# Convolution and pooling mixer followed by top-2 routed expert feed-forward

A Trainium2 kernel in raw Bass, and a series of changes to it. Each change is traced through the code, then its result is given.

The kernel mixes 1056 token rows through a gated convolution, a windowed pooling and a short convolution, projects and normalises them, and then sends each row through two of sixteen experts. Rows are handled in `NT` = 9 blocks; expert rows are gathered from `x1_dram` tile by tile, multiplied, and written to `y_dram`. Each expert's weights arrive as six raw units: sync loads them, the activation engine writes a high part (`hi_unit`, counted by `unit_hi`), and the vector or pool engine writes the remainder (`lo_unit`, counted by `unit_lo_most` or `unit_lo_rest`). TensorE multiplies high and low parts separately into PSUM. Every order between engines is an explicit semaphore wait on a running count, so each count must stand for the item that its waiter computes.

## The inputs

The reference program's inputs, by name, type and shape:

~~~text
x_prompt: float32 [1, 1024, 1024]
x_sample: float32 [8, 4, 1024]
state_conv_a: float32 [1, 8, 30, 384]
state_pool_b: float32 [1, 8, 15, 256]
state_conv_c: float32 [1, 8, 2, 384]
w_in: float32 [1, 1024, 2176]
b_in: float32 [1, 2176]
conv_a_w: float32 [1, 31, 384]
conv_a_b: float32 [1, 384]
ln_a_g: float32 [1, 384]
ln_a_b: float32 [1, 384]
w_pool: float32 [1, 4, 64, 64]
pool_scale: float32 [1, 256]
conv_c_w: float32 [1, 3, 384]
w_out: float32 [1, 1024, 1024]
b_out: float32 [1, 1024]
ln1_g: float32 [1, 1024]
ln1_b: float32 [1, 1024]
w_router_group: float32 [1, 1024, 4]
b_router_group: float32 [1, 4]
w_router_expert: float32 [1, 1024, 16]
b_router_expert: float32 [1, 16]
w_gate: float32 [1, 16, 1024, 512]
w_up: float32 [1, 16, 1024, 512]
w_down: float32 [1, 16, 512, 1024]
ln2_g: float32 [1, 1024]
ln2_b: float32 [1, 1024]
~~~

## The kernel

This version passes the check below. Parts that the changes do not touch are left out, as marked.

~~~python
from contextlib import ExitStack
import concourse.bass as bass
from concourse import mybir
F32 = mybir.dt.float32
F32R = mybir.dt.float32r
BF16 = mybir.dt.bfloat16
I32 = mybir.dt.int32
U32 = mybir.dt.uint32
ALU = mybir.AluOpType
ACT = mybir.ActivationFunctionType
AX = mybir.AxisListType.X
ds = bass.ds
P = 128
D = 1024
SEQ, DECB, DECT = 1024, 8, 4
NS = DECB * DECT
TOK = SEQ + NS
KD = D // P
NT = (TOK + P - 1) // P
GRP = TOK // 3
LASTP = SEQ - 2 * GRP
WA, WB, WC = 384, 256, 384
CA, CB, CC = WA // P, WB // P, WC // P
D_IN = 2 * WA + WB + 3 * WC
NCH = D_IN // P
TAPS, HA = 31, 30
HB = 15
HC = 2
NG, EPG = 4, 4
NE = NG * EPG
F = 512
KF = F // P
EPS = 1e-5
ALPHA = 2.0 ** 0.25
MAXT = (2 * TOK + NE * (P - 1)) // P
NTAB = MAXT + 2
YT = MAXT + 1
BLK_VAL, BLK_GATE, BLK_U, BLK_BG, BLK_CG, BLK_H = 0, CA, 2 * CA, 2 * CA + CB, 2 * CA + CB + CC, 2 * CA + CB + 2 * CC
ORDER = ([b for c in range(CA) for b in (BLK_VAL + c, BLK_GATE + c)] + [BLK_U, BLK_U + 1]
         + [b for c in range(CC) for b in (BLK_CG + c, BLK_H + c)] + [BLK_BG + c for c in range(CC)])
LA, LAS = HA + SEQ, HA + DECT
EXTA = CA * (LA + DECB * LAS)
LB, LBS = HB + SEQ, HB + DECT
LC, LCS = HC + SEQ, HC + DECT
OFF_B = 2 * 2 * D
OFF_C = OFF_B + CB * (LB + DECB * LBS)
OFF_STAGE = OFF_C + CC * (LC + DECB * LCS)
OFF_BC = 4 * 2 * D
RAWW = OFF_BC + 3 * D
class Tally:
    def __init__(self, sem):
        self.sem, self.n = sem, 0
    def __call__(self, ins, by=1):
        ins.then_inc(self.sem, by)
        self.n = self.n + by
        return self.n
def build(nc, x_prompt, x_sample, st_a, st_b, st_c, w_in, b_in, conv_a_w, conv_a_b, ln_a_g, ln_a_b,
          w_pool, pool_scale, conv_c_w, w_out, b_out, ln1_g, ln1_b, w_rg, b_rg, w_re, b_re,
          w_gate, w_up, w_down, ln2_g, ln2_b, y_p, y_s, na_p, na_s, nb_p, nb_s, nc_p, nc_s):
    x1_dram = nc.dram_tensor("x1_rows", (TOK, D), F32).ap()
    y_dram = nc.dram_tensor("expert_rows", (YT * P, D), F32).ap()
    xp, xs = x_prompt[0], x_sample.rearrange("b t d -> (b t) d")
    yp, ys = y_p[0], y_s.rearrange("b t d -> (b t) d")
    with ExitStack() as ctx:
        def sb(name, shape, dt):
            return ctx.enter_context(nc.sbuf_tensor(name, shape, dt))
        sems = {}
        def S(name):
            if name not in sems:
                sems[name] = ctx.enter_context(nc.semaphore(name))
            return sems[name]
        BIG = sb("BIG", [P, 2 * KD * TOK], F32R)
        WD = sb("WD", [P, 2 * KF * D], F32R)
        TH = sb("TH", [P, 3 * D], F32R)
        RAW = sb("RAW", [P, RAWW], F32)
        MIX = sb("MIX", [P, KD * TOK], F32)
        F2 = sb("F2", [P, 4 * TOK], F32)
        C = sb("C", [P, 912], F32)
        TRI = sb("TRI", [P, 2, P], BF16)
        NTI = sb("NTI", [P, 2 * NE + 1], I32)
        PS = ctx.enter_context(nc.psum_tensor("PS", [P, 8, 512], F32))
        col = [0]
        def const(n):
            a = col[0]
            col[0] += n
            assert col[0] <= 912
            return C[:, a:a + n]
# ... lines 88 to 94 left out
        def pcol(block):
            return pcB[:, block:block + 1] if isinstance(block, int) else pcB[:, ds(block, 1)]
        COL_CB, COL_G, COL_B, COL_PS, COL_CW = NCH, NCH + 3, NCH + 6, NCH + 9, NCH + 11
# ... lines 98 to 104 left out
        def ext(off, chunks, length, slen):
            a = RAW[:, off:off + chunks * length].rearrange("p (c t) -> p c t", c=chunks)
            o = off + chunks * length
            b = RAW[:, o:o + chunks * DECB * slen].rearrange("p (c b t) -> p c b t", c=chunks, b=DECB)
            return a, b
# ... lines 110 to 123 left out
        def mx(n):
            a = moff[0]
            moff[0] += n
            assert moff[0] <= KD * TOK
            return MIX[:, a:a + n]
        def bank(b, n=512, rows=P):
            return PS[0:rows, b, 0:n]
        def rows_of(i):
            return P if i < NT - 1 else TOK - (NT - 1) * P
        rc = rcnt.rearrange("p (c t) -> p c t", c=CB)
        L = wpool[:, 0:NT * 20].rearrange("p (i c) -> p i c", i=NT)
# ... lines 135 to 146 left out
        OHB = mx(2 * NT * NE).rearrange("p (k i e) -> p k i e", k=2, i=NT)
# ... lines 148 to 177 left out
        PER_A, PER_B = P // LAS, P // LBS
# ... lines 179 to 190 left out
        MB = {name: 6 + j % 2 for j, (name, _, _) in enumerate(jobs)}
        def misc_ready(eng, name):
            eng.wait_ge(S("misc_done"), job_no[name] + 1)
        def taps(eng, c, n, w_of, bias, P_, S_, out, sem, base):
            for j in range(n):
                parts = [(out[:, ds(c, 1), h * 512:(h + 1) * 512],
# ... lines 197 to 199 left out
                for h, (o, a) in enumerate(parts):
# ... lines 201 to 204 left out
                    else:
                        eng.wait_ge(sem, base + 3 * (j - 1) + h + 1)
                        ins = eng.scalar_tensor_tensor(o, a, w_of(j), o, ALU.mult, ALU.add)
                    ins.then_inc(sem, 1)
        N_U, N_C, N_BG = 2 * CA, 2 * CA + CB, 2 * CA + CB + 2 * CC
        LO_MOST, LO_REST = (0, 2, 3, 4), (1, 5)
        POOL_SCALES = (1, 4)
        DVE_SCALES = tuple(i for i in range(NT) if i not in POOL_SCALES)
        def lo_sem(u):
            return S("unit_lo_most" if u in LO_MOST else "unit_lo_rest")
        def wait_lo(eng, e, u):
            units = LO_MOST if u in LO_MOST else LO_REST
            eng.wait_ge(lo_sem(u), len(units) * e + units.index(u) + 1)
        def lo_unit(eng, e, u):
            h, l = unit_parts(u)
            eng.wait_ge(S("unit_hi"), 6 * e + u + 1)
            eng.tensor_tensor(l, unit_raw(u), h.bitcast(F32), ALU.subtract).then_inc(lo_sem(u), 1)
        def unit_parts(u):
            if u < 4:
                return wo[:, 0, 2 * u:2 * u + 2, :], wo[:, 1, 2 * u:2 * u + 2, :]
            return wd[:, 0, 2 * (u - 4):2 * (u - 3), :], wd[:, 1, 2 * (u - 4):2 * (u - 3), :]
        def unit_raw(u):
            return unit[u].rearrange("p (k n) -> p k n", k=2)
        def first_last(eng, e):
            return [eng.value_load(NTI[0:1, ds(e + h * NE, 1)], min_val=0, max_val=MAXT - 1) for h in range(2)]
        def expert_tiles(eng, tile):
            eng.wait_ge(S("counts_ready"), 3)
            def one(e, splits):
                first, last = first_last(eng, e)
                with eng.If(first < last):
                    with eng.Fori(first, last) as t:
                        tile(t, e, False)
                tile(last, e, splits)
# ... lines 238 to 240 left out
        def load_unit(sp, e, u):
            if u < 4:
                for h, w in enumerate((w_gate, w_up)):
                    src = w[0, ds(e, 1)].rearrange("a (p k) f -> p (a k) f", p=P)[:, 2 * u:2 * u + 2, :]
                    sp.dma_start(unit_raw(u)[:, :, h * F:(h + 1) * F], src).then_inc(S(f"unit_raw{u}"), 16)
            else:
                v = u - 4
                src = w_down[0, ds(e, 1), v * 2 * P:(v + 1) * 2 * P, :].rearrange("a (k p) n -> p (a k) n", p=P)
                sp.dma_start(unit_raw(u), src).then_inc(S(f"unit_raw{u}"), 16)
        def mix_lo(eng, i):
            M = rows_of(i)
            eng.wait_ge(S("mix_hi"), i + 1)
            eng.tensor_tensor(mhl[:, i % 2, 1, :, 0:M], mix[:, :, i * P:i * P + M],
                               mhl[:, i % 2, 0, :, 0:M].bitcast(F32), ALU.subtract).then_inc(S("mix_lo"), 1)
        def wo_lo(eng, u):
            eng.wait_ge(S("wo_hi"), u + 1)
            eng.tensor_tensor(unit_parts(u)[1], unit_raw(u), unit_parts(u)[0].bitcast(F32), ALU.subtract
                              ).then_inc(S("wo_lo"), 1)
        block = ctx.enter_context(nc.Block())
        @block.sync
        def _(sp):
            def load_x(i):
                sp.dma_start(xrow[i][0:rows_of(i)], xs if i == NT - 1 else xp[i * P:(i + 1) * P, :]
                             ).then_inc(S(f"x_rows{i}"), 16)
            def load_w(n, q, block_):
                src = w_in[0, :, ds(block_ * P, P)].rearrange("(k p) m -> p k m", p=P)
                sp.dma_start(wraw[q].rearrange("p (k m) -> p k m", k=KD), src).then_inc(S(f"win_raw{q}"), 16)
# ... lines 268 to 286 left out
            def win_pair(n, b0, b1):
                for q, b in enumerate((b0, b1)):
                    sp.wait_ge(S("win_lo"), n + q - 1)
                    load_w(n + q, q, b)
# ... lines 291 to 302 left out
            def load_wo(u):
                sp.dma_start(unit_raw(u), w_out[0, u * 2 * P:(u + 1) * 2 * P, :].rearrange("(k p) n -> p k n", p=P)
                             ).then_inc(S(f"wo_raw{u}"), 16)
            def load_t(i):
                sp.dma_start(trow[(i + 2) % 3][0:rows_of(i)], xs if i == NT - 1 else xp[i * P:(i + 1) * P, :]
                             ).then_inc(S(f"x_again{i % 3}"), 16)
            sp.wait_ge(S("state_out_bc"), 4)
# ... lines 310 to 336 left out
            for i in range(NT):
                sp.wait_ge(S("x1_ready"), i + 1)
                M = rows_of(i)
                sp.dma_start(x1_dram[i * P:i * P + M, :], trow[(i + 2) % 3][0:M]).then_inc(S("x1_stored"), 16)
                if i + 3 < NT:
                    sp.wait_ge(S("x1_stored"), 16 * (i + 1))
                    sp.wait_ge(S("x1_turned"), i + 1)
                    load_t(i + 3)
                if i == 0:
                    for u in range(4):
                        sp.wait_ge(S("wo_lo"), u + 1)
                        load_unit(sp, 0, u)
            sp.wait_ge(S("mix_lo"), NT)
            for u in (4, 5):
                load_unit(sp, 0, u)
            def load_expert(e):
                for u in range(6):
                    wait_lo(sp, e - 1, u)
                    load_unit(sp, e, u)
            load_expert(1)
            sp.wait_ge(S("counts_ready"), 3)
            sp.wait_ge(S("x1_stored"), 16 * NT)
            _first, last = first_last(sp, NE - 1)
            with sp.Fori(last + 1, YT) as t:
                sp.dma_start(y_dram[ds(t * P, P), :], x1_dram[0:P, :]).then_inc(S("rest_filled"), 16)
            with sp.Fori(2, NE) as e:
                load_expert(e)
            for u in range(6):
                wait_lo(sp, NE - 1, u)
            for i in range(NT):
                M = rows_of(i)
                sp.dma_start(x1c[i][0:M], x1_dram[i * P:i * P + M, :]).then_inc(S(f"x1_back{i}"), 16)
            sp.dma_start(bc_g2, ln2_g[0:1, :].to_broadcast((P, D))).then_inc(S("ln2_rows"), 16)
            sp.dma_start(bc_b2, ln2_b[0:1, :].to_broadcast((P, D))).then_inc(S("ln2_rows"), 16)
            for i in range(NT):
                sp.wait_ge(S("out_ready"), i + 1)
                sp.dma_start(ys if i == NT - 1 else yp[i * P:(i + 1) * P, :], x1c[i][0:rows_of(i)]
                             ).then_inc(S("stored"), 16)
            sp.wait_ge(S("stored"), 16 * NT)
        @block.gpsimd
        def _(pool):
            own = Tally(S("pool_setup"))
            def then(ins):
                pool.wait_ge(own.sem, own(ins))
            own(pool.memset(ident, 0.0))
            own(pool.memset(ones, 1.0))
# ... lines 383 to 387 left out
            own(pool.iota(tpos, [[1, HB + 1]], base=1, channel_multiplier=0, allow_small_or_imprecise_dtypes=True))
            pool.wait_ge(own.sem, own.n)
            pool.affine_select(out=ident, in_=ident, compare_op=ALU.not_equal, fill=1.0, base=0,
                               pattern=[[-1, P]], channel_multiplier=1).then_inc(S("ident_ready"), 1)
            pool.affine_select(out=TRI[:, 0, :], in_=TRI[:, 0, :], compare_op=ALU.is_gt, fill=0.0, base=0,
                               pattern=[[1, P]], channel_multiplier=-1).then_inc(S("ident_ready"), 1)
            def win_lo(n, q):
                pool.wait_ge(S("win_hi"), n + 1)
                pool.tensor_tensor(win[:, q, 1], wraw[q].rearrange("p (k m) -> p k m", k=KD),
                                   win[:, q, 0].bitcast(F32), ALU.subtract).then_inc(S("win_lo"), 1)
            def gate_mul(m, n, P_, S_, c, hist):
                pool.wait_ge(S("projected"), n)
# ... lines 400 to 416 left out
            pool.dma_start(brt[:, NG:], b_re[0:1, :].to_broadcast((P, NE))).then_inc(S("router_in"), 16)
            with pool.Fori(0, CA) as c:
                win_lo(2 * c + 2, 0)
                gate_mul(c, 2 * c + 2, aP, aS, c, HA)
# ... lines 421 to 423 left out
            def window_sum(c, i):
                lo, step = 2 ** (i + 1) - 1, 2 ** i
                a = bP[:, c] if i == 0 else t[(i - 1) % 2]
                b = bS[:, c] if i == 0 else u[(i - 1) % 2]
                if i > 0:
                    pool.wait_ge(sums.sem, sums.n)
                sums(pool.tensor_tensor(t[i % 2][:, lo:LB], a[:, lo:LB], a[:, lo - step:LB - step], ALU.add))
                sums(pool.tensor_tensor(u[i % 2][:, :, lo:LBS], b[:, :, lo:LBS], b[:, :, lo - step:LBS - step],
                                        ALU.add))
            def minus_token(c):
                pool.wait_ge(sums.sem, sums.n)
                m = mix[:, CA + c]
                for h in range(2):
# ... lines 437 to 442 left out
                pool.wait_ge(S("window_scaled"), c + 1)
                pool.tensor_tensor(m[:, 0:SEQ], m[:, 0:SEQ], bP[:, c, HB:], ALU.subtract).then_inc(S("pooled"), 1)
                ms = m[:, SEQ:].rearrange("p (b t) -> p b t", b=DECB)
                pool.tensor_tensor(ms, ms, bS[:, c, :, HB:], ALU.subtract).then_inc(S("pooled"), 1)
            def short_conv(c):
                o, p1, p2 = prods[c]
                pool.wait_ge(S("tap_products"), c + 1)
                pool.tensor_tensor(o, o, p1, ALU.add).then_inc(S("short_conv"), 1)
                pool.wait_ge(S("short_conv"), 2 * c + 1)
                pool.tensor_tensor(o, o, p2, ALU.add).then_inc(S("short_conv"), 1)
# ... lines 453 to 483 left out
            for i in range(NT - 1):
                M = rows_of(i)
                r = trow[(i + 2) % 3][0:M]
                if i + 2 < NT:
                    mix_lo(pool, i + 2)
                else:
                    pool.wait_ge(S("mix_lo"), NT)
                    for dst, n, base, step, mult in ((ig, P, 0, 1, 0), (it, NTAB, 0, 1, 0), (tokid[:, 0:NT], NT, 0, P, 0),
# ... lines 492 to 494 left out
                pool.wait_ge(S("x1_normed"), i + 1)
                pool.tensor_tensor(r, r, bc_g1[0:M], ALU.mult).then_inc(S("x1_scaled"), 1)
                pool.wait_ge(S("x1_scaled"), i + 1)
                pool.tensor_tensor(r, r, bc_b1[0:M], ALU.add).then_inc(S("x1_ready"), 1)
            pool.memset(carrier[:, 0:1], 0.0).then_inc(S("y_free"), 1)
            pool.memset(carrier[:, 1:2], 0.0).then_inc(S("y_copied"), 1)
            def gather(t):
                pool.tensor_copy(idxc, table[:, ds(t, 1)]).then_inc(S("index_copied"), 1)
                pool.wait_ge(S("index_copied"), t + 1)
                pool.tensor_tensor(carrier[:, 0:1], epsc, epsc, ALU.add)
                pool.indirect_dma_start(xg, None, x1_dram, bass.IndirectOffsetOnAxis(ap=idxc, axis=0)
                                        ).then_inc(S("rows_in"), 16)
            for u in (0, 2, 3, 4):
                lo_unit(pool, 0, u)
            pool.wait_ge(S("table_ready"), 1)
            pool.wait_ge(S("x1_stored"), 16 * NT)
            gather(0)
            pool.wait_ge(S("unit_lo_rest"), 1)
            lo_unit(pool, 0, 5)
            pool.wait_ge(S("xe_turned"), 1)
            gather(1)
            def tile(t, e, last):
                if last:
                    lo_unit(pool, e + 1, LO_REST[0])
                pool.wait_ge(S("xe_turned"), t + 2)
                gather(t + 2)
                pool.wait_ge(S("y_copied"), t + 2)
                pool.dma_start(y_dram[ds(t * P, P), :], yrow).then_inc(S("y_stored"), 16)
                if last:
                    lo_unit(pool, e + 1, LO_REST[1])
                pool.wait_ge(S("y_stored"), 16 * t + 16)
                pool.tensor_tensor(carrier[:, 1:2], epsc, epsc, ALU.add).then_inc(S("y_free"), 1)
# ... lines 527 to 531 left out
            pool.wait_ge(S("y_stored"), 16 * last + 16)
            pool.wait_ge(S("rows_in"), 16 * last + 48)
            pool.tensor_tensor(carrier[:, 2:3], epsc, epsc, ALU.add)
            def gather_y(i):
                M = rows_of(i)
# ... lines 537 to 545 left out
            for i in range(NT):
                M = rows_of(i)
                for n in (4, 5) if i == 0 else (i + 5,):
                    if n < NT:
                        gather_y(n)
                if i in POOL_SCALES:
                    pool.wait_ge(S("out_normed"), i + 1)
                    pool.tensor_tensor(x1c[i][0:M], x1c[i][0:M], bc_g2[0:M], ALU.mult).then_inc(S("out_scaled_pool"), 1)
                    pool.wait_ge(S("out_scaled_pool"), POOL_SCALES.index(i) + 1)
                else:
                    pool.wait_ge(S("out_scaled"), DVE_SCALES.index(i) + 1)
                pool.tensor_tensor(x1c[i][0:M], x1c[i][0:M], bc_b2[0:M], ALU.add).then_inc(S("out_ready"), 1)
        @block.scalar
        def _(act):
            def win_hi(n, q):
                act.wait_ge(S(f"win_raw{q}"), 16 * ((n - q) // 2 + 1) if isinstance(n, int) else (n - q) * 8 + 16)
                act.activation(win[:, q, 0], wraw[q].rearrange("p (k m) -> p k m", k=KD), ACT.Copy
                               ).then_inc(S("win_hi"), 1)
            win_hi(0, 0)
            def x_hi(i, q, M):
                act.wait_ge(S("x_turned"), i + 1)
                for h in range(2):
                    act.activation(xT[:, 0, 4 * h:4 * h + 4, ds(i * P, M)],
                                   bank(2 * q + h).rearrange("p (k m) -> p k m", k=4)[:, :, 0:M], ACT.Copy
                                   ).then_inc(S("x_hi"), 1)
            with act.Fori(0, 2) as i:
# ... lines 572 to 583 left out
            def to_ext(n, q, col_, P_, S_, c, hist, func=ACT.Identity):
                evacuate(n, q, col_, func,
                         lambda a, m: P_[:, ds(c, 1), hist + a:hist + a + m].rearrange("p a t -> p (a t)"),
                         S_[:, ds(c, 1), :, hist:hist + DECT].rearrange("p a b t -> p (a b) t"))
            def to_gs(n, q, col_, func):
                evacuate(n, q, col_, func, lambda a, m: gs[:, a:a + m],
                         gs[:, SEQ:].rearrange("p (b t) -> p b t", b=DECB))
# ... lines 591 to 604 left out
            def window_scale(c):
                act.wait_ge(S("window_sums"), 4 if c == 0 else 12)
                m = mix[:, CA + c]
                for h in range(2):
# ... lines 609 to 626 left out
            for c in range(CC):
# ... lines 628 to 635 left out
                if c == 1:
                    window_scale(1)
            def state_out(name, dst, rows, n, sem):
                misc_ready(act, name)
                act.activation(dst[0:rows], bank(MB[name], n, rows), ACT.Copy).then_inc(S(sem), 1)
            for j in range(3):
                state_out(f"a{j}", out_a[:, j, :], min(PER_A, DECB - PER_A * j) * LAS, WA, "state_out_a")
# ... lines 643 to 657 left out
            def square(g):
                act.wait_ge(S("centred"), 3 * (g + 1))
                if g > 0:
                    misc_ready(act, f"v{g - 1}")
                act.activation(squares, mix[:, 0:CA, g * GRP:(g + 1) * GRP], ACT.Square).then_inc(S("squared"), 1)
# ... lines 663 to 666 left out
            def deviation(g):
                misc_ready(act, f"v{g}")
                act.activation(stdev[g], bank(MB[f"v{g}"], GRP), ACT.Sqrt, bias=epsc, scale=1.0 / WA
                               ).then_inc(S("stdev_a"), 1)
# ... lines 671 to 677 left out
            def swish(g):
                for c in range(CA):
                    act.wait_ge(S("ln_a_norm"), 3 * g + c + 1)
                    m = mix[:, c, g * GRP:(g + 1) * GRP]
                    act.activation(m, m, ACT.Silu, bias=pcol(COL_B + c), scale=pcol(COL_G + c)
                                   ).then_inc(S("swished"), 1)
            def wo_hi(u):
                act.wait_ge(S("xT_used" if u < 3 else "multiplied"), u + 1 if u < 3 else NCH)
                act.wait_ge(S(f"wo_raw{u}"), 16)
                act.activation(unit_parts(u)[0], unit_raw(u), ACT.Copy).then_inc(S("wo_hi"), 1)
            def mix_hi(i):
                M = rows_of(i)
                act.activation(mhl[:, i % 2, 0, :, 0:M], mix[:, :, i * P:i * P + M], ACT.Copy).then_inc(S("mix_hi"), 1)
            swish(0)
            wo_hi(0)
# ... lines 693 to 702 left out
            def turn_copy(i):
                M = rows_of(i)
                act.wait_ge(S("x1_turned"), i + 1)
                act.wait_ge(S("routed"), i)
                act.activation(x1T[:, :, 0:M], PS[:, 4:6, :].rearrange("p b (k m) -> p (b k) m", k=4)[:, :, 0:M],
                               ACT.Copy).then_inc(S("x1T_ready"), 1)
            def hi_unit(e, u):
                h, _l = unit_parts(u)
                act.wait_ge(S(f"unit_raw{u}"), (32 if u < 4 else 16) * (e + 1))
                act.activation(h, unit_raw(u), ACT.Copy).then_inc(S("unit_hi"), 1)
            for i in range(NT):
                M = rows_of(i)
# ... lines 715 to 732 left out
            turn_copy(NT - 1)
            hi_unit(0, 3)
            act.wait_ge(S("logits_less"), 1)
            act.activation(g36[4], g36[3], ACT.Exp).then_inc(S("exps"), 1)
            act.wait_ge(S("logits_less"), 2)
            act.activation(g9[5], g9[4], ACT.Exp).then_inc(S("exps"), 1)
            for u in (4, 5):
                hi_unit(0, u)
            def xe_hi(t):
                act.wait_ge(S("xe_turned"), t + 1)
                act.activation(xe[:, 0], PS[:, 2:4, :].rearrange("p b (k m) -> p (b k) m", k=4), ACT.Copy
                               ).then_inc(S("xe_hi"), 1)
            for h, sem in enumerate(("half_turned", "xe_turned")):
                act.wait_ge(S(sem), 1)
                act.activation(xe[:, 0, 4 * h:4 * h + 4], bank(2 + h).rearrange("p (k m) -> p k m", k=4), ACT.Copy
                               ).then_inc(S("half_hi" if h == 0 else "xe_hi"), 1)
            def tile(t, e, last):
                act.wait_ge(S("first_half"), t + 1)
                act.activation(hid[:, 0:256], bank(0)[:, 0:256], ACT.Silu).then_inc(S("silu_done"), 1)
                act.wait_ge(S("hid_turned"), 2 * t + 1)
                act.activation(he[:, 0, 0:2, :], bank(4)[:, 0:256].rearrange("p (k m) -> p k m", k=2), ACT.Copy
                               ).then_inc(S("he_hi"), 1)
                if last:
                    for u in (0, 1):
                        act.wait_ge(S("unit_used"), 6 * t + u + 1)
                        hi_unit(e + 1, u)
                act.wait_ge(S("unit_used"), 6 * t + 4)
                act.activation(hid[:, 256:512], bank(1)[:, 0:256], ACT.Silu).then_inc(S("silu_done"), 1)
                xe_hi(t + 1)
                act.wait_ge(S("hid_turned"), 2 * t + 2)
                act.activation(he[:, 0, 2:4, :], bank(4)[:, 256:512].rearrange("p (k m) -> p k m", k=2), ACT.Copy
                               ).then_inc(S("he_hi"), 1)
                if last:
                    for u in (2, 3):
                        hi_unit(e + 1, u)
                act.wait_ge(S("unit_used"), 6 * t + 6)
                act.wait_ge(S("y_free"), t + 1)
                act.activation(yrow, PS[:, 5:7, :].rearrange("p b n -> p (b n)"), ACT.Copy).then_inc(S("y_copied"), 1)
                if last:
                    for u in (4, 5):
                        hi_unit(e + 1, u)
            expert_tiles(act, tile)
            def diagonals(i):
                for c in range(2):
                    act.activation(diag[:, i % 2, c], ident, ACT.Copy, scale=wgt[:, c, i:i + 1]
                                   ).then_inc(S("diag_made"), 1)
            diagonals(0)
            diagonals(1)
            for i in range(NT):
                M = rows_of(i)
                act.wait_ge(S(f"x1_back{i}"), 16)
                act.activation(x1c[i][0:M], x1c[i][0:M], ACT.Copy, scale=ALPHA).then_inc(S("x1_alpha"), 1)
            for i in range(NT):
                M = rows_of(i)
# ... lines 787 to 795 left out
        def _(dve):
            own = Tally(S("dve_setup"))
            for c in range(CB):
                for h in range(2):
                    w = 2.0 ** (2 * c + h + 1)
                    own(dve.memset(winv[64 * h:64 * h + 64, c:c + 1], 1.0 / w))
                    own(dve.memset(wmin[64 * h:64 * h + 64, c:c + 1], w))
            dve.wait_ge(own.sem, own.n)
            dve.wait_ge(S("ident_ready"), 2)
            for c in range(CB):
                own(dve.tensor_scalar(rc[:, c], tpos, wmin[:, c:c + 1], None, ALU.min))
            dve.wait_ge(own.sem, own.n)
            dve.reciprocal(rcnt, rcnt).then_inc(S("rcnt_ready"), 1)
            def x_lo(i, q, M):
# ... lines 810 to 831 left out
            def conv_a(c):
                dve.wait_ge(S("gate_mul"), 2 * (c + 1))
                taps(dve, c, TAPS, lambda j: pcA[:, ds(j * CA + c, 1)], pcol(COL_CB + c), aP, aS, mix,
                     S("conv_taps"), 3 * TAPS * c)
# ... lines 836 to 868 left out
            dve.wait_ge(S("ln1_rows"), 48)
            def stats(i, r, sem):
                q, M = i % 2, rows_of(i)
                for h in range(2):
                    dve.bn_stats(bn[q][0:M, h], r[:, h * 512:(h + 1) * 512]).then_inc(S("bn_steps" + sem), 1)
                dve.wait_ge(S("bn_steps" + sem), 2 * (i + 1))
                dve.bn_aggr(mv[q][0:M], bn[q][0:M].rearrange("p h s -> p (h s)")).then_inc(S("stats" + sem), 1)
            def scales(i, sem):
                q, M = i % 2, rows_of(i)
                dve.wait_ge(S("stdev" + sem), i + 1)
                dve.reciprocal(rstd[q][0:M], sd[q][0:M]).then_inc(S("norm" + sem), 1)
                dve.wait_ge(S("norm" + sem), 2 * i + 1)
                dve.scalar_tensor_tensor(nmr[q][0:M], mv[q][0:M, 0:1], -1.0, rstd[q][0:M], ALU.mult, ALU.mult
                                         ).then_inc(S("norm" + sem), 1)
            def logits(i):
                M = rows_of(i)
                dve.wait_ge(S("routed"), i + 1)
                dve.tensor_tensor(L[0:M, i, :], bank(6, NG + NE, M), brt[0:M], ALU.add).then_inc(S("logits"), 1)
            for i in range(NT):
                M = rows_of(i)
# ... lines 889 to 894 left out
                    dve.tensor_tensor(r[:, h * 512:(h + 1) * 512], bank(2 * (i % 2) + h, rows=M),
                                      r[:, h * 512:(h + 1) * 512], ALU.add).then_inc(S("out_taken"), 1)
                dve.wait_ge(S("out_taken"), 2 * (i + 1))
                if i >= 2:
                    dve.wait_ge(S("x1_normed"), i - 1)
                stats(i, r, "1")
                scales(i, "1")
                if i > 1:
                    logits(i - 2)
            dve.wait_ge(S("x1_normed"), NT)
            dve.wait_ge(S("x1_scaled"), NT - 1)
            dve.tensor_tensor(r, r, bc_g1[0:M], ALU.mult).then_inc(S("x1_scaled"), 1)
            logits(NT - 2)
            dve.wait_ge(S("x1_scaled"), NT)
            dve.wait_ge(S("x1_ready"), NT - 1)
            dve.tensor_tensor(r, r, bc_b1[0:M], ALU.add).then_inc(S("x1_ready"), 1)
            lo_unit(dve, 0, 1)
            logits(NT - 1)
            step = Tally(S("route_steps"))
            def do(ins):
                dve.wait_ge(step.sem, step(ins))
            def over(a, n):
                return a.rearrange("p (i o) -> p i o", o=1).to_broadcast((P, NT, n))
            def last4(a):
                return a.rearrange("p (o c) -> p o c", o=1).to_broadcast((P, NT, NG))
            dve.wait_ge(S("logits"), NT)
            dve.wait_ge(S("logits_cleared"), 1)
            dve.wait_ge(S("route_consts"), 5)
            G, E = L[:, :, 0:NG], L[:, :, NG:]
            def first_max(v, top, eq, ohv, m):
                do(dve.tensor_reduce(top, v, AX, ALU.max))
                do(dve.tensor_tensor(eq, v, over(top, NG), ALU.is_equal))
                do(dve.tensor_tensor(eq, eq, last4(dsc), ALU.mult))
                do(dve.tensor_reduce(m, eq, AX, ALU.max))
                do(dve.tensor_tensor(ohv, last4(dsc), over(m, NG), ALU.is_equal))
            gmax, gsum, gp, v1, dv, ex, v2, m9, w1, rs = g9
            eq, ohg, oh1, gd, ge, esel, oh2, esel2 = g36
            first_max(G, gmax, eq, ohg, m9)
            dve.tensor_tensor(gd, G, over(gmax, NG), ALU.subtract).then_inc(S("logits_less"), 1)
            do(dve.tensor_tensor(prod, E.rearrange("p i (g j) -> p i g j", g=NG),
                                 ohg.rearrange("p i (g o) -> p i g o", o=1).to_broadcast((P, NT, NG, EPG)), ALU.mult))
# ... lines 936 to 938 left out
            first_max(esel2, v2, eq, oh2, m9)
            dve.tensor_tensor(dv, v2, v1, ALU.subtract).then_inc(S("logits_less"), 1)
            for OH, oh in ((OH1, oh1), (OH2, oh2)):
                do(dve.tensor_tensor(OH, ohg.rearrange("p i (g o) -> p i g o", o=1).to_broadcast((P, NT, NG, EPG)),
# ... lines 943 to 953 left out
            do(dve.tensor_tensor_scan(inc, ones[:, 0:NE], ntf, 0.0, ALU.mult, ALU.add))
            do(dve.tensor_tensor(exc, inc, ntf, ALU.subtract))
            dve.tensor_copy(NTI[:, 0:NE], exc).then_inc(S("counts_ready"), 1)
            dve.tensor_scalar(NTI[:, NE:2 * NE], inc, -1.0, None, ALU.add).then_inc(S("counts_ready"), 1)
# ... lines 958 to 987 left out
            do(dve.reciprocal(gp, gsum))
            do(dve.tensor_scalar(rs, ex, 1.0, None, ALU.add))
            do(dve.reciprocal(rs, rs))
            do(dve.tensor_tensor(wgt[:, 0], rs, gp, ALU.mult))
            do(dve.tensor_tensor(wgt[:, 1], wgt[:, 0], ex, ALU.mult))
            dve.wait_ge(S("table_sum"), 1)
            do(dve.tensor_copy(tabf, bank(6, 2 * NTAB)))
            dve.tensor_tensor(table, tabf[:, 0:NTAB], tabf[:, NTAB:], ALU.add).then_inc(S("table_ready"), 1)
            def xe_lo(t):
                dve.wait_ge(S("xe_hi"), t + 1)
                dve.tensor_tensor(xe[:, 1], PS[:, 2:4, :].rearrange("p b (k m) -> p (b k) m", k=4),
                                  xe[:, 0].bitcast(F32), ALU.subtract).then_inc(S("xe_lo"), 1)
            for h, sem in enumerate(("half_hi", "xe_hi")):
                dve.wait_ge(S(sem), 1)
                ins = dve.tensor_tensor(xe[:, 1, 4 * h:4 * h + 4], bank(2 + h).rearrange("p (k m) -> p k m", k=4),
                                        xe[:, 0, 4 * h:4 * h + 4].bitcast(F32), ALU.subtract)
            ins.then_inc(S("xe_lo"), 1)
            def tile(t, e, last):
                def hidden(h):
                    dve.wait_ge(S("silu_done"), 2 * t + h + 1)
                    v = hid[:, h * 256:(h + 1) * 256]
                    dve.tensor_tensor(v, v, bank(h)[:, 256:512], ALU.mult).then_inc(S("hidden"), 1)
                def he_lo(h):
                    dve.wait_ge(S("he_hi"), 2 * t + h + 1)
                    dve.tensor_tensor(he[:, 1, 2 * h:2 * h + 2, :],
                                      bank(4)[:, h * 256:(h + 1) * 256].rearrange("p (k m) -> p k m", k=2),
                                      he[:, 0, 2 * h:2 * h + 2, :].bitcast(F32), ALU.subtract).then_inc(S("he_lo"), 1)
                hidden(0)
                he_lo(0)
                if last:
                    lo_unit(dve, e + 1, 0)
                hidden(1)
                he_lo(1)
                xe_lo(t + 1)
                if last:
                    for u in (2, 3, 4):
                        lo_unit(dve, e + 1, u)
            expert_tiles(dve, tile)
            dve.memset(carrier[:, 3:4], 0.0).then_inc(S("tiles_left"), 1)
            dve.wait_ge(S("ln2_rows"), 32)
            def finish(i):
                M = rows_of(i)
                dve.wait_ge(S("out_normed"), i + 1)
                dve.tensor_tensor(x1c[i][0:M], x1c[i][0:M], bc_g2[0:M], ALU.mult).then_inc(S("out_scaled"), 1)
            for i in range(NT):
                M = rows_of(i)
# ... lines 1034 to 1047 left out
        def _(pe):
            def turn(out, in_, n):
                return pe.transpose(out, in_, ident[0:n, 0:n])
            pe.wait_ge(S("ident_ready"), 2)
            for i in range(NT):
# ... lines 1053 to 1056 left out
                for c in range(KD):
                    mm = turn(bank(2 * q + c // 4)[:, (c % 4) * P:(c % 4) * P + M], xrow[i][0:M, c * P:(c + 1) * P], M)
                mm.then_inc(S("x_turned"), 1)
            def project(n, q, between=(), used=None):
# ... lines 1061 to 1072 left out
            def turn_small():
                pe.wait_ge(S("vectors_in"), 16 * 7)
                turn(bank(4, TAPS * CA), vec_rows[0:TAPS * CA, 0, :], TAPS * CA).then_inc(S("small_turned"), 1)
                turn(bank(4)[:, P:P + 37], vec_rows[0:37, 1, :], 37).then_inc(S("small_turned"), 1)
                pe.wait_ge(S("states_in"), 16 * 4)
                for h in range(2):
# ... lines 1079 to 1096 left out
            def job(name):
                j = job_no[name]
                if j >= 2:
                    _n, s_, v = jobs[j - 2]
                    pe.wait_ge(S(s_), v)
                return bank(MB[name])
            def summed(name, src):
                o = job(name)
                for c in range(CA):
                    mm = pe.matmul(o[:, 0:GRP], ones, src(c), start=(c == 0), stop=(c == CA - 1))
                mm.then_inc(S("misc_done"), 1)
# ... lines 1108 to 1114 left out
            def sequences(S_, c, b0, n):
                return S_[:, c, b0:b0 + n, :].rearrange("p b t -> p (b t)")
            nb0 = min(PER_B, DECB)
            def state_a(j):
                return lambda: turn_rows(f"a{j}", lambda c: sequences(aS, c, PER_A * j, min(PER_A, DECB - PER_A * j)), chunks=CA)
            def state(name, chunks, *srcs):
                return lambda: turn_rows(name, *srcs, chunks=chunks)
            def pool_linear(c, g):
                return lambda: pe.matmul(job(f"p{c}{g}")[:, 0:GRP], wpool[:, c * P:(c + 1) * P],
                                         mix[:, CA + c, g * GRP:(g + 1) * GRP], start=True, stop=True
                                         ).then_inc(S("misc_done"), 1)
            def mean(g):
                def run():
                    pe.wait_ge(S("conv_taps"), 3 * TAPS * CA)
                    summed(f"m{g}", lambda c: mix[:, c, g * GRP:(g + 1) * GRP])
                return run
            def variance(g):
                def run():
                    pe.wait_ge(S("squared"), g + 1)
                    summed(f"v{g}", lambda c: squares[:, c])
                return run
# ... lines 1136 to 1153 left out
            def route(i):
                M = rows_of(i)
                pe.wait_ge(S("x1T_ready"), i + 1)
                pe.wait_ge(S("router_in"), 64)
                if i > 0:
                    pe.wait_ge(S("logits"), i)
                for c in range(KD):
                    mm = pe.matmul(bank(6, NG + NE, M), x1T[:, c, 0:M], wrt[:, c * 20:(c + 1) * 20],
                                   start=(c == 0), stop=(c == KD - 1))
                mm.then_inc(S("routed"), 1)
            def turn_x1(i):
                M = rows_of(i)
# ... lines 1166 to 1168 left out
                for c in range(KD):
                    mm = turn(bank(4 + c // 4)[:, (c % 4) * P:(c % 4) * P + M],
                              trow[(i + 2) % 3][0:M, c * P:(c + 1) * P], M)
                mm.then_inc(S("x1_turned"), 1)
            for i in range(NT):
                M = rows_of(i)
# ... lines 1175 to 1206 left out
            for c in range(2):
                pe.wait_ge(S("one_hot"), c + 1)
                for i in range(NT):
                    M = rows_of(i)
                    mm = pe.matmul(bank(6, 2 * NTAB), ohp[0:M, c, i], oht[0:M, c, i].rearrange("p h m -> p (h m)"),
                                   start=(c + i == 0), stop=(c == 1 and i == NT - 1))
            mm.then_inc(S("table_sum"), 1)
            def turn_xe(t):
                pe.wait_ge(S("rows_in"), 16 * t + 16)
                for c in range(KD):
                    mm = turn(bank(2 + c // 4)[:, (c % 4) * P:(c % 4 + 1) * P], xg[:, c:D:KD], P)
                mm.then_inc(S("xe_turned"), 1)
            def turn_hid(h):
                for c in (2 * h, 2 * h + 1):
                    mm = turn(bank(4)[:, c * P:(c + 1) * P], hid[:, c * P:(c + 1) * P], P)
                mm.then_inc(S("hid_turned"), 1)
            pe.wait_ge(S("rows_in"), 16)
            for c in range(KD):
                mm = turn(bank(2 + c // 4)[:, (c % 4) * P:(c % 4 + 1) * P], xg[:, c:D:KD], P)
                if c == KD // 2 - 1:
                    mm.then_inc(S("half_turned"), 1)
            mm.then_inc(S("xe_turned"), 1)
            def tile(t, e, last):
                pe.wait_ge(S("xe_lo"), t + 1)
                for h in range(2):
                    for c in range(KD):
                        if h == 0 and c % 2 == 0:
                            wait_lo(pe, e, c // 2)
                        for xs_, ws in ((0, 0), (0, 1), (1, 0)):
                            w = wo[:, ws, c, :].rearrange("p (s f) -> p s f", s=2)[:, :, h * 256:(h + 1) * 256]
                            mm = pe.matmul(bank(h), xe[:, xs_, c, :], w, start=(c == 0 and xs_ + ws == 0),
                                           stop=(c == KD - 1 and xs_ == 1))
                        if h == 0 and c == KD - 1:
                            mm.then_inc(S("first_half"), 1)
                        if h == 1 and c % 2 == 1:
                            mm.then_inc(S("unit_used"), 1)
                        if h == 1 and c == 3:
                            pe.wait_ge(S("hidden"), 2 * t + 1)
                            turn_hid(0)
                turn_xe(t + 1)
                pe.wait_ge(S("he_lo"), 2 * t + 1)
                pe.wait_ge(S("y_copied"), t + 1)
                wait_lo(pe, e, 4)
                for c in range(KF):
                    for hs, ws in ((0, 0), (0, 1), (1, 0)):
                        for h in range(2):
                            mm = pe.matmul(bank(5 + h), he[:, hs, c, :], wd[:, ws, c, h * 512:(h + 1) * 512],
                                           start=(c == 0 and hs + ws == 0), stop=(c == KF - 1 and hs == 1))
                    if c % 2 == 1:
                        mm.then_inc(S("unit_used"), 1)
                    if c == 0:
                        pe.wait_ge(S("hidden"), 2 * t + 2)
                        turn_hid(1)
                    if c == 1:
                        pe.wait_ge(S("he_lo"), 2 * t + 2)
                        wait_lo(pe, e, 5)
            expert_tiles(pe, tile)
            pe.wait_ge(S("tiles_left"), 1)
            for i in range(NT):
                M = rows_of(i)
# ... lines 1267 to 1275 left out
_INS = ["x_prompt", "x_sample", "state_conv_a", "state_pool_b", "state_conv_c", "w_in", "b_in", "conv_a_w",
# ... lines 1277 to 1279 left out
_OUTS = [(1, SEQ, D), (DECB, DECT, D), (1, 1, HA, WA), (1, DECB, HA, WA), (1, 1, HB, WB), (1, DECB, HB, WB),
         (1, 1, HC, WC), (1, DECB, HC, WC)]
def kernel(**inputs):
    import numpy as _np
    import concourse.bacc as _bacc
    from concourse import mybir as _mybir
# ... lines 1286 to 1288 left out
    for name in _INS:
        a = _np.ascontiguousarray(inputs[name])
        arrays[f"in_{name}"] = a
        args.append(nc.dram_tensor(f"in_{name}", a.shape, _mybir.dt.from_np(a.dtype), kind="ExternalInput").ap())
    for i, shape in enumerate(_OUTS):
        args.append(nc.dram_tensor(f"out_{i}", shape, _mybir.dt.float32, kind="ExternalOutput").ap())
# ... lines 1295 to 1298 left out
~~~

## The check

Each version is built for the chip and then run in the instruction-level simulator with its race detector on. The run must end, and the outputs must be finite and agree with the reference within bounds. A version can fail by a data race (a PSUM bank conflict among them), a semaphore race, a deadlock, NaN or inf, wrong values, a read of memory that it has not written, or a refusal by the build. The simulator fills memory that was never written with NaN and refuses most reads of bytes that still belong to an earlier tile.

## Change 1, to the kernel above

~~~diff
--- before.py
+++ after.py
@@ -504,13 +504,13 @@
                 pool.tensor_tensor(carrier[:, 0:1], epsc, epsc, ALU.add)
                 pool.indirect_dma_start(xg, None, x1_dram, bass.IndirectOffsetOnAxis(ap=idxc, axis=0)
                                         ).then_inc(S("rows_in"), 16)
-            for u in (0, 2, 3, 4):
+            for u in (0, 2, 3, 4, 5):
+                if u == 5:
+                    pool.wait_ge(S("unit_lo_rest"), 1)
                 lo_unit(pool, 0, u)
             pool.wait_ge(S("table_ready"), 1)
             pool.wait_ge(S("x1_stored"), 16 * NT)
             gather(0)
-            pool.wait_ge(S("unit_lo_rest"), 1)
-            lo_unit(pool, 0, 5)
             pool.wait_ge(S("xe_turned"), 1)
             gather(1)
             def tile(t, e, last):
~~~

It moves `lo_unit(pool, 0, 5)`, with its `unit_lo_rest` wait, from after `gather(0)` into the loop that precedes the `table_ready` wait. Two things are to be checked: whether `unit_hi` can reach 6 without anything that the pool engine issues after that loop, and whether `unit_lo_rest` still counts unit 1 before unit 5, as `wait_lo` assumes.

`lo_unit(pool, 0, 5)` waits for `unit_hi` >= 6. The activation engine makes counts 5 and 6 in `for u in (4, 5):`, after both of its `logits_less` waits. `lo_unit(pool, 0, 4)` stands in the same loop and needs count 5, so the loop already lies behind those waits. From 5 to 6 the only further condition is `unit_raw5` >= 16. Sync loads unit 5 after nine counts of `x1_ready` and `mix_lo` >= `NT`. The pool engine has made eight of those `x1_ready` counts and passed its own `mix_lo` wait in its row loop; the ninth is the vector engine's. Nothing issued after the loop is needed.

`unit_lo_rest` is raised by `lo_unit(dve, 0, 1)`, by this call, and afterwards in the pool engine's `tile`. The wait for 1 stands directly before `lo_unit(pool, 0, 5)`, so only the vector engine can satisfy it. Its unit 1 needs `unit_hi` >= 2, and `lo_unit(pool, 0, 2)` has already seen 3. Unit 1 therefore makes count 1 and unit 5 makes count 2, which are the values `2 * 0 + 0 + 1` and `2 * 0 + 1 + 1` that `wait_lo` computes.

Verdict: it passes the check.

Result: the version passed the check.

## Change 2, to the kernel above

~~~diff
--- before.py
+++ after.py
@@ -509,7 +509,6 @@
             pool.wait_ge(S("table_ready"), 1)
             pool.wait_ge(S("x1_stored"), 16 * NT)
             gather(0)
-            pool.wait_ge(S("unit_lo_rest"), 1)
             lo_unit(pool, 0, 5)
             pool.wait_ge(S("xe_turned"), 1)
             gather(1)
~~~

It removes the pool engine's wait for `unit_lo_rest` to reach 1 between `gather(0)` and `lo_unit(pool, 0, 5)`. Two things are to be checked: whether the vector engine's `lo_unit(dve, 0, 1)` is ordered before the pool engine's increment of `unit_lo_rest` by the remaining waits, such as that on `table_ready`, and whether `wait_lo` for units 1 and 5 of expert 0 passes only once that unit's low part is written.

`lo_unit(dve, 0, 1)` stands in the vector engine's queue before `logits(NT - 1)`, the whole chain of `do(...)` steps, and the `tensor_tensor` that raises `table_ready`. The Trainium skill's TensorE page calls this queue strict FIFO, and its VectorE page reports that one intervening vector op was enough to remove the stale reads that it measured after an unwaited write; here there are dozens, each `do` also waiting for its own count. Unit 1's low part is thus written and counted before `table_ready` reaches 1. The pool engine waits for `table_ready` before `gather(0)`, hence before `lo_unit(pool, 0, 5)`. The `unit_hi` >= 6 inside that call says the same: `hi_unit(0, 5)` follows `logits_less` >= 2, which the vector engine raises after unit 1.

`wait_lo` for expert 0 asks `unit_lo_rest` >= 1 for unit 1 and >= 2 for unit 5. The vector engine's increment is the first and the pool engine's is the second. The third comes from `lo_unit(pool, e + 1, LO_REST[0])` in the pool engine's `tile`, which is issued after `gather(1)`. So 1 can only mean unit 1, and 2 means that both low parts are written.

Verdict: it passes the check.

Result: the version passed the check.

## Change 3, to the kernel above

~~~diff
--- before.py
+++ after.py
@@ -505,6 +505,8 @@
                 pool.indirect_dma_start(xg, None, x1_dram, bass.IndirectOffsetOnAxis(ap=idxc, axis=0)
                                         ).then_inc(S("rows_in"), 16)
             for u in (0, 2, 3, 4):
+                if u == 3:
+                    pool.wait_ge(S("unit_lo_rest"), 1)
                 lo_unit(pool, 0, u)
             pool.wait_ge(S("table_ready"), 1)
             pool.wait_ge(S("x1_stored"), 16 * NT)
~~~

It adds a pool-engine wait for `unit_lo_rest` to reach 1 before `lo_unit(pool, 0, 3)`, and keeps the later wait before `lo_unit(pool, 0, 5)`. Two things are to be checked: whether the vector engine can finish `lo_unit(dve, 0, 1)` without anything that the pool engine issues after the new wait, and whether `unit_hi` can reach 2 without the low parts of units 3 and 4.

Ahead of `lo_unit(dve, 0, 1)` the vector engine waits for `x1_scaled` at `NT - 1` = 8 and `x1_ready` at 8. The pool engine supplies both in `for i in range(NT - 1):`, which ends before the new wait. The ninth of each is the vector engine's own. `logits(NT - 2)` needs `routed` >= 8, made by `route(7)`, which waits for `logits` >= 7 from the vector loop and for the copied rows. None of this comes from the low parts or gathers that the pool engine issues after the new wait, so `unit_lo_rest` reaches 1.

`lo_unit(dve, 0, 1)` also needs `unit_hi` >= 2. The pool engine issues `lo_unit(pool, 0, 0)` and `lo_unit(pool, 0, 2)` first, and the latter waits for `unit_hi` >= 3, so 2 is already passed when the new wait is met. `hi_unit` waits only for `unit_raw{u}`, and sync loads units 0 to 3 of expert 0 behind `wo_lo`. The first sync wait on an expert's low parts is in `load_expert(1)`, so units 3 and 4 play no part. `wait_ge` does not lower a count, so the later wait for 1 passes too, and `unit_lo_most` keeps the order 0, 2, 3, 4.

Verdict: it passes the check.

Result: the version passed the check.
